# A change to a kernel

A Trainium2 kernel in Tile for eight cores. Each change is traced through the code before it is run; then its result is given, and at the end why.

## The inputs

From the reference program:

~~~python
D_MODEL = 2048
BATCH = 1
SEQ = 256
DEPTH = 2
N_MIXERS = 2
N_S5 = (DEPTH + 1) // 2
N_CONV = DEPTH // 2
S5_GROUP = 16
S5_GROUPS = D_MODEL // S5_GROUP
S5_STATE = 64
S5_CHUNK = 128
DT_MIN = 1e-3
DT_MAX = 1e-1
CONV_WIDTH = 31
D_FF = ((8 * D_MODEL + 3 * 256 - 1) // (3 * 256)) * 256
ALPHA = (2 * DEPTH) ** 0.25
BETA = (8 * DEPTH) ** -0.25
LN_EPS = 1e-5
N_MOD = 6
kernel_name = 'hybrid_s5_conformer_conv_deepnorm_adaln'
_drawn_inputs = setup_float32
def setup_float32(seed: int = 0) -> dict:
    key = jax.random.key(0)
    ks = jax.random.split(key, 24)
    f32 = jnp.float32
    D, G, P, I, F, W = D_MODEL, S5_GROUPS, S5_STATE, S5_GROUP, D_FF, CONV_WIDTH
    nrm = lambda k, shape, s: jax.random.normal(k, shape, f32) * s
    n_idx = jnp.arange(P, dtype=f32)
    return {
        'x': nrm(ks[0], (BATCH, SEQ, D), 1.0),
        'c': nrm(ks[1], (BATCH, D), 1.0),
        'ada_w': nrm(ks[2], (DEPTH, D, N_MOD * D), 0.1 * D ** -0.5),
        'ada_b': nrm(ks[3], (DEPTH, N_MOD * D), 0.01),
        'ln_g': 1.0 + nrm(ks[4], (DEPTH, 2, D), 0.01),
        'ln_b': nrm(ks[5], (DEPTH, 2, D), 0.01),
        's5_lam_re': -0.5 + nrm(ks[6], (N_S5, G, P), 0.01),
        's5_lam_im': math.pi * n_idx + nrm(ks[7], (N_S5, G, P), 0.01),
        's5_log_dt': jax.random.uniform(ks[8], (N_S5, G), f32, math.log(DT_MIN), math.log(DT_MAX)),
        's5_b_re': nrm(ks[9], (N_S5, G, P, I), (2 * I) ** -0.5),
        's5_b_im': nrm(ks[10], (N_S5, G, P, I), (2 * I) ** -0.5),
        's5_c_re': nrm(ks[11], (N_S5, G, I, P), (2 * P) ** -0.5),
        's5_c_im': nrm(ks[12], (N_S5, G, I, P), (2 * P) ** -0.5),
        's5_d': nrm(ks[13], (N_S5, D), 1.0),
        's5_w_glu': nrm(ks[14], (N_S5, D, 2 * D), BETA * D ** -0.5),
        'cv_w_pw1': nrm(ks[15], (N_CONV, D, 2 * D), D ** -0.5),
        'cv_w_dw': nrm(ks[16], (N_CONV, W, D), W ** -0.5),
        'cv_b_dw': nrm(ks[17], (N_CONV, D), 0.01),
        'cv_norm_g': 1.0 + nrm(ks[18], (N_CONV, D), 0.01),
        'cv_norm_b': nrm(ks[19], (N_CONV, D), 0.01),
        'cv_w_pw2': nrm(ks[20], (N_CONV, D, D), BETA * D ** -0.5),
        'ffn_w_gu': nrm(ks[21], (DEPTH, D, 2 * F), D ** -0.5),
        'ffn_w_down': nrm(ks[22], (DEPTH, F, D), BETA * F ** -0.5),
    }
def setup_float32(seed=0):
    import zlib
    import numpy as np
    out = dict(_drawn_inputs(seed))
    spreads = {}
    factors = {'ada_b': 6.92,
     'ln_g': 2.769,
     'ln_b': 2.701,
     's5_lam_re': 64.0,
     's5_lam_im': 64.0,
     's5_log_dt': 64.0,
     's5_b_re': 64.0,
     's5_b_im': 64.0,
     's5_c_re': 64.0,
     's5_c_im': 64.0,
     'cv_b_dw': 8.0,
     'cv_norm_g': 64.0,
     'cv_norm_b': 64.0}
    for name, (base, spread) in spreads.items():
        noise = np.random.default_rng([zlib.crc32(name.encode()), seed]).standard_normal(out[name].shape)
        drawn = base * np.exp(spread * noise) if base else spread * noise
        out[name] = __import__('jax').numpy.asarray(drawn.astype(out[name].dtype))
    for name, factor in factors.items():
        out[name] = (out[name] * factor).astype(out[name].dtype)
    return out
def setup_inputs():
    return {k: jnp.asarray(v).astype(jnp.bfloat16) for k, v in setup_float32(0).items()}
~~~

## The kernel

This version passes the check below. Parts that the changes do not touch are left out, as marked.

~~~python
import math
from concourse import bass, mybir
BF = mybir.dt.bfloat16
F32 = mybir.dt.float32
I32 = mybir.dt.int32
I16 = mybir.dt.int16
ALU = mybir.AluOpType
ACTF = mybir.ActivationFunctionType
AX = mybir.AxisListType
GROUPS = [list(range(8))]
CORES = ("core_a", "core_b", "hbm")
D = 2048
# ... lines 13 to 15 left out
W = 31
# ... lines 17 to 36 left out
def kernel(tc, ins, outs):
    from contextlib import ExitStack
    with ExitStack() as es:
        _kernel(tc, ins, outs, es)
def _kernel(tc, ins, outs, es):
    nc = tc.nc
    V, S, G, PE, SP = nc.vector, nc.scalar, nc.gpsimd, nc.tensor, nc.sync
    sync_dep = mybir.DependencyInfo(mybir.DependencyClass.Sync, mybir.DependencyReason.DATA)
    cpool = es.enter_context(tc.sbuf_pool(name="const", bufs=1))
    spool = es.enter_context(tc.sbuf_pool(name="scr", bufs=1))
    wpool = es.enter_context(tc.sbuf_pool(name="wts", bufs=1))
    psum = es.enter_context(tc.psum_pool(name="ps", bufs=1))
    def ct(shape, dt, name):
        return cpool.tile(shape, dt, name=name, tag=name)
    def st(shape, dt, tag, bufs=2):
        return spool.tile(shape, dt, name=tag, tag=tag, bufs=bufs)
    def mmps(shape=(128, 512), dt=F32):
        return psum.tile(list(shape), dt, name="mm", tag="mm", bufs=6)
    def auxps(shape=(128, 512), dt=F32):
        return psum.tile(list(shape), dt, name="aux", tag="aux", bufs=2)
    pid = SP.partition_id()
    identf = ct([128, 128], F32, "identf")
    G.memset(identf[:], 0.0)
    G.affine_select(out=identf[:], in_=identf[:], compare_op=ALU.not_equal, fill=1.0, base=0, pattern=[[-1, 128]], channel_multiplier=1)
    ident = ct([128, 128], BF, "ident")
    V.tensor_copy(ident[:], identf[:])
    NK = 41
    kvi = ct([128, NK], F32, "kvi")
    G.iota(kvi[:, 0:9], [[1, 9]], base=0, channel_multiplier=0, allow_small_or_imprecise_dtypes=True)
    G.iota(kvi[:, 9:41], [[8, 32]], base=0, channel_multiplier=0, allow_small_or_imprecise_dtypes=True)
    vrow = ct([128, 128], BF, "vrow")
# ... lines 68 to 85 stand in the diff
    lamrow = ct([8, 2, 128], BF, "lamrow")
    S.dma_start(out=lamrow[:, 0, :], in_=ins["s5_lam_re"][0].rearrange("(a e) p -> a (e p)", e=2))
    S.dma_start(out=lamrow[:, 1, :], in_=ins["s5_lam_im"][0].rearrange("(a e) p -> a (e p)", e=2))
    dtrow = ct([8, 2], BF, "dtrow")
    S.dma_start(out=dtrow[:], in_=ins["s5_log_dt"][0].rearrange("(a e) -> a e", e=2))
    braw = ct([128, 2, 8, 16], BF, "braw")
    S.dma_start(out=braw[:, 0], in_=ins["s5_b_re"][0].rearrange("(a e) p i -> (e p) a i", e=2))
    S.dma_start(out=braw[:, 1], in_=ins["s5_b_im"][0].rearrange("(a e) p i -> (e p) a i", e=2))
    craw = ct([128, 2, 2, 2, 64], BF, "craw")
    for ri, nm in enumerate(("s5_c_re", "s5_c_im")):
        src = ins[nm][0].rearrange("(h g) o p -> (g o) h p", h=2)
        S.dma_start(out=craw[:, ri, :, 0, :], in_=src)
    xtok = ct([128, 2, 256], BF, "xtok")
    S.dma_start(out=xtok[:], in_=ins["x"][0].rearrange("(b p) n -> p b n", p=128))
    OFF = {}
    o = 24
    for nm, n in (("s5_d", 2), ("ln_g", 8), ("ln_b", 8), ("cv_b_dw", 2), ("cv_w_dw", 62), ("cv_norm_g", 2), ("cv_norm_b", 2)):
        OFF[nm] = o
        o += n
    def load_vrow():
        own = bass.ds(pid * 256, 256)
        SP.dma_start(out=vrow[0:24, :], in_=ins["ada_b"].rearrange("l (m n) -> (l m) n", m=6)[:, own].rearrange("a (j n) -> a j n", n=128))
        G.dma_start(out=vrow[24:26, :], in_=ins["s5_d"].rearrange("l (j n) -> (l j) n", n=128))
        for nm in ("ln_g", "ln_b"):
            SP.dma_start(out=vrow[OFF[nm] : OFF[nm] + 8, :], in_=ins[nm].rearrange("l t n -> (l t) n")[:, own].rearrange("a (j n) -> a j n", n=128))
# ... lines 111 to 118 stand in the diff
        for q in range(2):
            t = slot()[:, 0:2048].rearrange("p (k n) -> p k n", k=8)
            for e in range(2):
                wload(t[:, 4 * e : 4 * e + 4], src[:, 8 * q + 4 * e : 8 * q + 4 * e + 4, :])
            ts.append(t)
        return lambda k, c: ts[k // 8][:, k % 8, 128 * c : 128 * c + 128]
    def load_ada(l, m):
        return load_mat(ins["ada_w"][l, :, bass.ds(pid * 256 + m * 2048, 256)])
    def load_cols(w, off):
        return load_mat(w[:, bass.ds(pid * 256 + off, 256)])
    def load_gu(l):
        ts = []
        for q in range(8):
            t = slot()[:, 0:2816].rearrange("p (k n) -> p k n", k=2)
            for gv in range(2):
                src = ins["ffn_w_gu"][l, 256 * q : 256 * q + 256, bass.ds(pid * FL + gv * FF, FL)]
                wload(t[:, :, gv * FL : gv * FL + FL], src.rearrange("(k p) n -> p k n", p=128))
            ts.append(t)
        return ts
    def load_down(l):
        ts = []
        for q in range(4):
            t = slot()
            w = ins["ffn_w_down"][l, :, 512 * q : 512 * q + 512]
            for a, b in ((0, 3), (3, 5)):
                wload(t[:, 512 * a : 512 * b].rearrange("p (k n) -> p k n", k=b - a), w[64 + 128 * a : 64 + 128 * b].rearrange("(k p) n -> p k n", p=128))
            wload(t[64:128, 2560:3072], w[0:64, :])
            ts.append(t)
        return ts
    w_sc = load_ada(0, 1)
    load_vrow()
    nrow = ct([32, 128], BF, "nrow")
    for i, nm in enumerate(("cv_norm_g", "cv_norm_b")):
        G.dma_start(out=nrow[16 * i : 16 * i + 16, :], in_=ins[nm][0].rearrange("(k n) -> k n", n=128))
    w_sh = load_ada(0, 0)
    w_gt = load_ada(0, 2)
    ps = auxps()
    PE.matmul(ps[:, 0:16], lhsT=crow[:], rhs=ident[0:16, 0:16], start=True, stop=True)
    cth = ct([128, 16], F32, "cth")
    S.activation(cth[:], ps[:, 0:16], ACTF.Tanh, scale=0.5)
    ch = ct([128, 16], F32, "ch")
    V.tensor_scalar(out=ch[:], in0=ps[:, 0:16], scalar1=0.5, scalar2=None, op0=ALU.mult)
    cact = ct([128, 16], BF, "cact")
    V.scalar_tensor_tensor(out=cact[:], in0=cth[:], scalar=1.0, in1=ch[:], op0=ALU.add, op1=ALU.mult)
    ldt = ct([8, 2, 64], BF, "ldt")
    V.tensor_copy(ldt[:], dtrow[:].unsqueeze(2).broadcast_to([8, 2, 64]))
    ps = auxps()
    PE.matmul(ps[:, 0:8], lhsT=lamrow[:, 0, :], rhs=ident[0:8, 0:8], start=True, stop=True)
    PE.matmul(ps[:, 8:16], lhsT=lamrow[:, 1, :], rhs=ident[0:8, 0:8], start=True, stop=True)
    PE.matmul(ps[:, 16:24], lhsT=ldt[:].rearrange("a e p -> a (e p)"), rhs=ident[0:8, 0:8], start=True, stop=True)
# ... lines 169 to 171 left out
    S.activation(dt[:], ps[:, 16:24], ACTF.Exp)
    lrt = ct([128, 2, 8], F32, "lrt")
    V.tensor_tensor(out=lrt[:], in0=lam[:], in1=dt[:].unsqueeze(1).broadcast_to([128, 2, 8]), op=ALU.mult)
# ... lines 175 to 178 left out
    CW2 = 2 * math.pi - CW1
    PI_ = 3.1415925
    def tables_a(a, b):
# ... lines 182 to 184 left out
        V.tensor_tensor(out=angr[:, k], in0=lrt[:, 0, :].unsqueeze(1).broadcast_to(sh_), in1=kb, op=ALU.mult)
        S.activation(Emag[:, k], angr[:, k], ACTF.Exp)
        V.tensor_tensor(out=ang[:, k], in0=lrt[:, 1, :].unsqueeze(1).broadcast_to(sh_), in1=kb, op=ALU.mult)
        V.tensor_scalar(out=nr[:, k], in0=ang[:, k], scalar1=1.0 / (2 * math.pi), scalar2=MAGIC, op0=ALU.mult, op1=ALU.add)
        V.tensor_scalar(out=nr[:, k], in0=nr[:, k], scalar1=MAGIC, scalar2=None, op0=ALU.subtract)
        V.scalar_tensor_tensor(out=ang[:, k], in0=nr[:, k], scalar=-CW1, in1=ang[:, k], op0=ALU.mult, op1=ALU.add)
        V.scalar_tensor_tensor(out=ang[:, k], in0=nr[:, k], scalar=-CW2, in1=ang[:, k], op0=ALU.mult, op1=ALU.add)
        V.tensor_scalar(out=ang[:, k], in0=ang[:, k], scalar1=PI_, scalar2=-PI_, op0=ALU.min, op1=ALU.max)
    def tables_b(a, b):
        k = slice(a, b)
        S.activation(sn[:, k], ang[:, k], ACTF.Sin)
        S.activation(cs[:, k], ang[:, k], ACTF.Sin, scale=0.5)
        S.activation(cs[:, k], cs[:, k], ACTF.Square)
        V.tensor_scalar(out=cs[:, k], in0=cs[:, k], scalar1=-2.0, scalar2=1.0, op0=ALU.mult, op1=ALU.add)
# ... lines 199 to 201 left out
    V.tensor_tensor(out=pw[:, 0], in0=Emag[:, 0:9, :], in1=cs[:, 0:9, :], op=ALU.mult)
    V.tensor_tensor(out=pw[:, 1], in0=Emag[:, 0:9, :], in1=sn[:, 0:9, :], op=ALU.mult)
    pwx = st([128, 2, 9, 8, 16], BF, "gz1", 1)
    S.copy(pwx[:, 0], pw[:, 0].unsqueeze(3).broadcast_to([128, 9, 8, 16]))
    G.tensor_copy(pwx[:, 1], pw[:, 1].unsqueeze(3).broadcast_to([128, 9, 8, 16]))
    den = ct([128, 2, 8], F32, "den")
    V.tensor_tensor(out=den[:], in0=lam[:], in1=lam[:], op=ALU.mult)
    rden = ct([128, 8], F32, "rden")
    V.tensor_tensor(out=rden[:], in0=den[:, 0], in1=den[:, 1], op=ALU.add)
    V.reciprocal(rden[:], rden[:])
    rl = ct([128, 2, 8], F32, "rl")
    V.tensor_tensor(out=rl[:], in0=lam[:], in1=rden[:].unsqueeze(1).broadcast_to([128, 2, 8]), op=ALU.mult)
    am1 = ct([128, 8], F32, "am1")
    V.tensor_scalar(out=am1[:], in0=pw[:, 0, 1, :], scalar1=1.0, scalar2=None, op0=ALU.subtract)
# ... lines 216 to 218 left out
    V.tensor_tensor(out=cf[:, 0], in0=am1[:], in1=rl[:, 0], op=ALU.mult)
    V.tensor_tensor(out=tcf[:, 0], in0=ai1, in1=rl[:, 1], op=ALU.mult)
    V.tensor_tensor(out=cf[:, 1], in0=ai1, in1=rl[:, 0], op=ALU.mult)
    V.tensor_tensor(out=tcf[:, 1], in0=am1[:], in1=rl[:, 1], op=ALU.mult)
    V.tensor_tensor(out=cf[:, 0], in0=cf[:, 0], in1=tcf[:, 0], op=ALU.add)
    V.tensor_tensor(out=cf[:, 1], in0=cf[:, 1], in1=tcf[:, 1], op=ALU.subtract)
# ... lines 225 to 229 left out
    V.tensor_tensor(out=tB[0][:], in0=braw[:, 0], in1=cr_, op=ALU.mult)
    V.tensor_tensor(out=tB[1][:], in0=braw[:, 1], in1=ci_, op=ALU.mult)
    V.tensor_tensor(out=tB[2][:], in0=braw[:, 1], in1=cr_, op=ALU.mult)
    V.tensor_tensor(out=tB[3][:], in0=braw[:, 0], in1=ci_, op=ALU.mult)
    V.tensor_tensor(out=Bb[:, 0], in0=tB[0][:], in1=tB[1][:], op=ALU.subtract)
    V.tensor_tensor(out=Bb[:, 1], in0=tB[2][:], in1=tB[3][:], op=ALU.add)
    sZ = [128, 8, 8, 16]
    def pbc(ri, k0):
# ... lines 238 to 251 stand in the diff
    ps = auxps((128, 2, 2, 128), BF)
    for ri in range(2):
        for h in range(2):
            PE.transpose(ps[:, ri, h, :], craw[:, ri, h].rearrange("p d q -> p (d q)"), ident[:])
    for ri in range(2):
        for e in range(2):
            pp = slice(64 * e, 64 * e + 64)
            src = ps[pp, ri].rearrange("p h (a e o) -> p (h a) e o", a=4, e=2)[:, :, e, :]
            V.tensor_copy(Cc[pp, ri], src)
            V.tensor_scalar(out=Cp[pp, ri, :, e], in0=src, scalar1=1.0 - 2.0 * ri, scalar2=None, op0=ALU.mult)
    ps = auxps()
    PE.matmul(ps[:, 0:128], lhsT=vrow[:], rhs=ident[:], start=True, stop=True)
    vec = ct([128, 128], F32, "vec")
    S.copy(vec[:], ps[:, 0:128])
    ps = auxps()
    PE.matmul(ps[:, 0:32], lhsT=nrow[:], rhs=ident[0:32, 0:32], start=True, stop=True)
    cvn = ct([128, 2, 16], F32, "cvn")
    V.tensor_copy(cvn[:], ps[:, 0:32].rearrange("p (a k) -> p a k", a=2))
    def vcol(nm, idx=0):
        return vec[:, OFF[nm] + 2 * idx : OFF[nm] + 2 * idx + 2]
    mods = [ct([128, 6, 2], F32, f"mod{l}") for l in range(2)]
    def gemv(l, m, w):
        ps = auxps()
        for j in range(2):
            for k in range(16):
                PE.matmul(ps[:, j : j + 1], lhsT=w(k, j), rhs=cact[:, k : k + 1], start=(k == 0), stop=(k == 15))
        V.tensor_tensor(out=mods[l][:, m, :], in0=ps[:, 0:2], in1=vec[:, 12 * l + 2 * m : 12 * l + 2 * m + 2], op=ALU.add)
        return mods[l][:, m, :]
    def plus1(t, name, scale=1.0):
        r = ct([128, 2], F32, name)
        V.tensor_scalar(out=r[:], in0=t, scalar1=1.0, scalar2=scale, op0=ALU.add, op1=ALU.mult)
        return r
    def gb(l, which, sc1, sh, name):
        g = ct([128, 2], F32, name + "g")
        b = ct([128, 2], F32, name + "b")
        V.tensor_tensor(out=g[:], in0=vcol("ln_g", 2 * l + which), in1=sc1[:], op=ALU.mult)
        V.tensor_tensor(out=b[:], in0=vcol("ln_b", 2 * l + which), in1=sc1[:], op=ALU.mult)
        V.tensor_tensor(out=b[:], in0=b[:], in1=sh, op=ALU.add)
        return g, b
    H = 128
    FM = 264
# ... lines 293 to 304 stand in the diff
        sq = st([128, 2, H], F32, "sq")
        S.activation(sq[:], z, ACTF.Square)
        return sq
    def stats_mm(z, sq, dst):
# ... lines 309 to 335 stand in the diff
        dg = st([128, 2, H], F32, "dg")
        V.tensor_scalar(out=dg[:, 0, :], in0=identf[:], scalar1=y[:], scalar2=None, op0=ALU.mult)
        V.tensor_scalar(out=dg[:, 1, :], in0=identf[:], scalar1=nm[:], scalar2=None, op0=ALU.mult)
        ps = auxps()
        PE.matmul(ps[:, 0:256], lhsT=onesf[:], rhs=dg[:].rearrange("p a t -> p (a t)"), start=True, stop=True)
        ab = st([128, 2, H], dt_, "ab" if dt_ == F32 else "abb", 2)
        S.copy(ab[:], ps[:, 0:256].rearrange("p (a t) -> p a t", a=2))
        return ab
    def new_msg(gp, bp, hf):
        msg = st([128, FM], I16, "msg")
        if hf == 0:
            m = msg[:, 0:260].bitcast(BF).rearrange("p (j n) -> p j n", j=2)
            V.tensor_copy(m[:, :, 128], gp[:])
            V.tensor_copy(m[:, :, 129], bp[:])
        else:
            V.memset(msg[:, 0:260].rearrange("p (j n) -> p j n", j=2)[:, :, 128:130], 0)
        return msg
    def fill_msg(msg, z, gp):
        for j in range(2):
            V.tensor_scalar(out=msg[:, 130 * j : 130 * j + 128].bitcast(BF), in0=z[:, j, :], scalar1=gp[:, j : j + 1], scalar2=None, op0=ALU.mult)
    def mstat(t):
        return t[..., 260:264].bitcast(F32)
    def zk(zall, hf, k):
        r, j = divmod(k, 2)
        n = 130 if hf == 0 else 128
        return zall[:, r, 130 * j : 130 * j + n].bitcast(BF)
    def ztiles():
        return [st([128, 8, FM], I16, f"gz{h}", 1) for h in range(2)]
    def ytiles():
        return [st([128, 8, 256], BF, f"gy{h}", 1) for h in range(2)]
# ... lines 366 to 368 left out
        V.tensor_scalar(out=g[:], in0=vcol("ln_g", 2 * l + which), scalar1=ALPHA, scalar2=None, op0=ALU.mult)
        V.tensor_scalar(out=b[:], in0=vcol("ln_b", 2 * l + which), scalar1=ALPHA, scalar2=None, op0=ALU.mult)
        return g, b
    def ln_own(z, ab, g, b):
        sh_ = [128, 2, H]
        t = st(sh_, F32, "lnt")
        ax = st(sh_, F32, "ax")
        V.tensor_tensor(out=t[:], in0=z[:], in1=ab[:, 0, :].unsqueeze(1).broadcast_to(sh_), op=ALU.mult)
        V.tensor_tensor(out=t[:], in0=t[:], in1=ab[:, 1, :].unsqueeze(1).broadcast_to(sh_), op=ALU.add)
        for j in range(2):
            S.activation(ax[:, j, :], t[:, j, :], ACTF.Identity, scale=g[:, j : j + 1], bias=b[:, j : j + 1])
        return ax
    def fold2(ps, ab, ex):
        sh_ = [128, 2, H]
        t = st(sh_, F32, "ft", 3)
        V.tensor_tensor(out=t[:], in0=ps[:, :, 0:128], in1=ab[:, 0, :].unsqueeze(1).broadcast_to(sh_), op=ALU.mult)
        for q in range(2):
            V.scalar_tensor_tensor(out=t[:, q, :], in0=ab[:, 1, :], scalar=ex[:, q, 0:1], in1=t[:, q, :], op0=ALU.mult, op1=ALU.add)
        return t
    def exb(l, n):
# ... lines 389 to 406 stand in the diff
            def gu_tile(i):
                p = pair_ps()
                if i < 5:
                    for gv in range(2):
                        c0 = gv * (FL + 64) + 128 * i
                        for k in range(16):
                            PE.matmul(p[:, gv, 0:n], lhsT=gu[k // 2][:, k % 2, c0 : c0 + 128], rhs=zk(zall[hf], hf, k), start=(k == 0), stop=(k == 15))
                else:
                    for k in range(16):
                        PE.matmul(p[:, 0, 0:n], lhsT=gu[k // 2][:, k % 2, 640:768], rhs=zk(zall[hf], hf, k), start=(k == 0), stop=(k == 15))
                return p
            def epi(i, p):
                if hf == 0:
                    if i < 5:
                        V.tensor_copy(ex[:, i], p[:, :, 128:130])
                    else:
                        V.tensor_copy(ex[:, 5, 0], p[:, 0, 128:130])
                if i < 5:
                    t = fold2(p, ab, ex[:, i])
                    S.activation(sg[0:64, i], t[64:128, 0, :], ACTF.Silu, bias=ex[64:128, i, 0, 1:2])
                    S.activation(sg[64:128, (i - 1) % 6], t[0:64, 0, :], ACTF.Silu, bias=ex[0:64, i, 0, 1:2])
                    tvs[i] = t[:, 1, :]
                    if i == 0:
                        V.scalar_tensor_tensor(out=hid[64:128, 5, :], in0=tvs[5][64:128], scalar=ex[64:128, 5, 0, 1:2], in1=sg[64:128, 5], op0=ALU.add, op1=ALU.mult)
                    for c in [i - 1] * (i > 0) + [4] * (i == 4):
                        V.scalar_tensor_tensor(out=hid[:, c, :], in0=tvs[c], scalar=ex[:, c, 1, 1:2], in1=sg[:, c], op0=ALU.add, op1=ALU.mult)
                else:
                    t = st([128, H], F32, "ftm")
                    V.tensor_tensor(out=t[:], in0=p[:, 0, 0:128], in1=ab[:, 0, :], op=ALU.mult)
                    V.scalar_tensor_tensor(out=t[:], in0=ab[:, 1, :], scalar=ex[:, 5, 0, 0:1], in1=t[:], op0=ALU.mult, op1=ALU.add)
# ... lines 437 to 471 stand in the diff
            PE.matmul(p[:, 0:256], lhsT=ident[:], rhs=pin[:, r, :], start=(r == 0), stop=(r == 7))
        z = st([128, 2, H], F32, "z", 3)
        for j in range(2):
            V.scalar_tensor_tensor(out=z[:, j, :], in0=p[:, 128 * j : 128 * j + 128], scalar=gtf1[:, j : j + 1], in1=ax[:, j, :], op0=ALU.mult, op1=ALU.add)
        return z
    sc = gemv(0, 1, w_sc)
    sc1 = plus1(sc, "sc1_0")
    sh = gemv(0, 0, w_sh)
    ps = auxps((128, 2, 256), BF)
    for j in range(2):
        for tb in range(2):
            PE.transpose(ps[:, j, 128 * tb : 128 * tb + 128], xtok[:, tb, 128 * j : 128 * j + 128], ident[:])
    xT = ct([128, 2, 256], BF, "xT")
    S.copy(xT[:], ps[:])
    u32 = ct([128, 2, 256], F32, "u32")
    ub = ct([128, 2, 256], BF, "ub")
    for j in range(2):
        S.activation(u32[:, j, :], xT[:, j, :], ACTF.Identity, scale=sc1[:, j : j + 1], bias=sh[:, j : j + 1])
        V.tensor_scalar(out=ub[:, j, :], in0=xT[:, j, :], scalar1=sc1[:, j : j + 1], scalar2=sh[:, j : j + 1], op0=ALU.mult, op1=ALU.add)
    ax0 = ct([128, 2, 256], F32, "ax0")
    S.mul(ax0[:], xT[:], ALPHA)
    cmul(Zp, 0, Bb)
# ... lines 494 to 499 left out
    for h in range(2):
        wt = st([128, 2, 8, 128], BF, "pout", 2)
        for ri in range(2):
            ps = mmps((128, 8, 128), BF)
            for k in range(8):
                PE.transpose(ps[:, k, :], Zp[:, ri, k, 4 * h : 4 * h + 4].rearrange("p a e i -> p (a e i)"), ident[:])
            if ri == 0:
                V.tensor_copy(wt[:, ri], ps[:])
            else:
                S.copy(wt[:, ri], ps[:])
        WinT.append(wt)
    ubv = ub[:].rearrange("p j (c s) -> p j c s", s=T8)
    sps = [mmps((128, 2, 2, NC_)) for _ in range(4)]
    for h in range(2):
        for ri in range(2):
            for s in range(T8):
                for g4 in range(4):
                    pp = slice(32 * g4, 32 * g4 + 32)
                    PE.matmul(sps[g4][:, h, ri, :], lhsT=WinT[h][pp, ri, T8 - 1 - s, :], rhs=ubv[pp, h, :, s], start=(s == 0), stop=(s == T8 - 1))
    Ssb = st([128, 2, 8, NC_], F32, "Ssb", 1)
    for g4 in range(4):
        dst = Ssb[:].rearrange("p r (h g) c -> p g h r c", g=4)[:, g4]
        if g4 % 2 == 0:
            V.tensor_copy(dst, sps[g4][:])
        else:
            S.copy(dst, sps[g4][:])
    psM = auxps()
    psMv = psM[:].rearrange("p (h k o) -> p h k o", h=2, k=8)
    for gp in range(8):
        h, g4 = divmod(gp, 4)
        for k in range(8):
            for ri in range(2):
                PE.matmul(
                    psMv[32 * g4 : 32 * g4 + 32, h, k, :],
                    lhsT=Zp[:, ri, k, gp].rearrange("p e i -> p (e i)"),
                    rhs=Cp[:, ri, gp].rearrange("p e o -> p (e o)"),
                    start=(ri == 0), stop=(ri == 1),
# ... lines 537 to 541 left out
    V.tensor_tensor(out=r1[:], in0=Ssb[:, 0], in1=cosT, op=ALU.mult)
    G.tensor_tensor(out=r2[:], in0=Ssb[:, 1], in1=sinT, op=ALU.mult)
    V.tensor_tensor(out=r3[:], in0=Ssb[:, 1], in1=cosT, op=ALU.mult)
    G.tensor_tensor(out=r4[:], in0=Ssb[:, 0], in1=sinT, op=ALU.mult)
    V.tensor_tensor(out=r1[:], in0=r1[:], in1=r2[:], op=ALU.add)
    V.tensor_tensor(out=r3[:], in0=r3[:], in1=r4[:], op=ALU.subtract)
    Gs = st([128, 2, 8, NC_], F32, "Gs", 1)
    fl = lambda t: t.rearrange("p a c -> p (a c)")
    V.tensor_tensor_scan(out=fl(Gs[:, 0]), data0=fl(rho[:]), data1=fl(r1[:]), initial=0.0, op0=ALU.mult, op1=ALU.add)
    V.tensor_tensor_scan(out=fl(Gs[:, 1]), data0=fl(rho[:]), data1=fl(r3[:]), initial=0.0, op0=ALU.mult, op1=ALU.add)
    q1, q2, q3, q4 = (st(sR, F32, "rr", 4) for i in range(4))
    V.tensor_tensor(out=q1[:], in0=Gs[:, 0], in1=cosT, op=ALU.mult)
    G.tensor_tensor(out=q4[:], in0=Gs[:, 0], in1=sinT, op=ALU.mult)
    V.tensor_tensor(out=q2[:], in0=Gs[:, 1], in1=sinT, op=ALU.mult)
    G.tensor_tensor(out=q3[:], in0=Gs[:, 1], in1=cosT, op=ALU.mult)
    Hb = ct([128, 2, 8, NC_], BF, "Hb")
    V.tensor_tensor(out=Hb[:, 0], in0=q1[:], in1=q2[:], op=ALU.subtract)
    V.scalar_tensor_tensor(out=Hb[:, 1], in0=q3[:], scalar=-1.0, in1=q4[:], op0=ALU.mult, op1=ALU.subtract)
    Mbd = st([128, 2, 8, 128], BF, "gz0", 1)
    G.memset(Mbd[:], 0.0)
    G.memset(ZC[:, 1], 0.0)
    for g4 in range(4):
# ... lines 564 to 570 stand in the diff
    glu_v = load_cols(ins["s5_w_glu"][0], 0)
    glu_g = load_cols(ins["s5_w_glu"][0], 2048)
    w_shf = load_ada(0, 3)
    yt = ytiles()
    X = Exchange(yt)
    ysend = ct([128, 2, 256], BF, "ysend")
    for h in range(2):
        py = mmps()
        pyv = py[:, 0:256].rearrange("p (c s) -> p c s", s=T8)
        for k in range(T8):
            PE.matmul(pyv[:, :, k:T8], lhsT=Mbd[:, h, k, :], rhs=ubv[:, h, :, 0 : T8 - k], start=(k == 0), stop=False, skip_group_check=True)
        for j in range(T8):
            for ri in range(2):
                for g4 in range(4):
                    gp = 4 * h + g4
                    PE.matmul(
                        pyv[32 * g4 : 32 * g4 + 32, 1:NC_, j],
                        lhsT=CW[:, ri, j, gp].rearrange("p e o -> p (e o)"),
                        rhs=Hb[:, ri, gp, 0 : NC_ - 1],
                        start=False, stop=(j == T8 - 1 and ri == 1), skip_group_check=True,
                    )
        y = st([128, 256], F32, "ft", 3)
        V.scalar_tensor_tensor(out=y[:], in0=u32[:, h, :], scalar=vcol("s5_d")[:, h : h + 1], in1=py[:, 0:256], op0=ALU.mult, op1=ALU.add)
        S.activation(ysend[:, h, :], y[:], ACTF.Gelu_apprx_tanh)
        X.send(h, ysend[:, h, :])
    X.close()
    sh = gemv(0, 3, w_shf)
    g1, b1 = gb(0, 0, plus1(sc, "sc1_0f"), sh, "gb0f")
    glu = [[pair_ps(128) for j in range(2)] for hf in range(2)]
    def glu_mm(hf, j, jj, first, last):
        for q, w in enumerate((glu_v, glu_g)):
            for r in range(8):
                PE.matmul(glu[hf][j][:, q, :], lhsT=w(2 * r + jj, j), rhs=yt[jj][:, r, 128 * hf : 128 * hf + 128], start=(first and r == 0 and q == 0), stop=(last and r == 7), skip_group_check=True)
    zall = ztiles()
    zs, msgs, sqs = [], [], []
    def glu_epi(hf):
        z = st([128, 2, H], F32, "z", 3)
        for j in range(2):
            p = glu[hf][j]
            th = st([128, H], F32, "th")
            S.activation(th[:], p[:, 1, :], ACTF.Tanh, scale=0.5)
            V.scalar_tensor_tensor(out=th[:], in0=th[:], scalar=1.0, in1=p[:, 0, :], op0=ALU.add, op1=ALU.mult)
            V.scalar_tensor_tensor(out=z[:, j, :], in0=th[:], scalar=hg[:, j : j + 1], in1=ax0[:, j, 128 * hf : 128 * hf + 128], op0=ALU.mult, op1=ALU.add)
        zs.append(z)
    def pre_send(hf, z, gp, bp):
        sq = square_of(z[:])
        msg = new_msg(gp, bp, hf)
        fill_msg(msg, z, gp)
        stats_mm(z[:], sq, mstat(msg[:]))
        return msg
    for hf in range(2):
        for j in range(2):
            glu_mm(hf, j, 0, True, False)
    X = Exchange(zall)
    glu_mm(0, 0, 1, False, True)
    glu_mm(0, 1, 1, False, True)
# ... lines 627 to 698 stand in the diff
    axs = []
    for hf in range(2):
        cv = st([128, 2, H], F32, "cv")
        cmsg = new_msg(None, None, 1)
        pc = mmps()
        for j in range(2):
            for t in range(W):
                PE.matmul(pc[:, 128 * j : 128 * j + 128], lhsT=diag[:, j, t, :], rhs=vpad[:, j, 128 * hf + t : 128 * hf + t + 128], start=(t == 0), stop=(t == W - 1))
        for j in range(2):
            S.activation(cv[:, j, :], pc[:, 128 * j : 128 * j + 128], ACTF.Identity, bias=vcol("cv_b_dw")[:, j : j + 1])
# ... lines 709 to 731 stand in the diff
        s4 = [128, 8, 2, H]
        a4 = act.rearrange("p (r j) n -> p r j n", j=2)
        for c in range(4):
            rr = slice(2 * c, 2 * c + 2)
            s4 = [128, 2, 2, H]
            V.tensor_tensor(out=a4[:, rr], in0=src[:, rr, :, 0:128], in1=ab[:, 0, :].unsqueeze(1).unsqueeze(1).broadcast_to(s4), op=ALU.mult)
# ... lines 738 to 767 stand in the diff
        msg = st([128, FM], I16, "msg")
        V.memset(msg[:, 256:260], 0)
        ps = auxps((128, 256), BF)
        for j in range(2):
# ... lines 772 to 781 stand in the diff
            S.activation(ot[:, rr], fin[hf][:, rr, 0:256].bitcast(BF), ACTF.Identity, scale=y[:], bias=nm[:])
            gv = lambda i: gbo[:, i, 1024 * c : 1024 * c + 1024].rearrange("p (r n) -> p r n", n=256)
            V.tensor_tensor(out=ot[:, rr], in0=ot[:, rr], in1=gv(0), op=ALU.mult)
            V.tensor_tensor(out=ot[:, rr], in0=ot[:, rr], in1=gv(1), op=ALU.add)
            SP.dma_start(out=outs[0][0, 128 * hf : 128 * hf + 128, 1024 * c : 1024 * c + 1024].rearrange("p (r n) -> p r n", n=256), in_=ot[:, rr])
~~~

## The check

Each version is built for the chip and then run in the instruction-level simulator with its race detector on. The run must end, and the outputs must be finite and agree with the reference within bounds. A version can fail by a data race, a semaphore race, a deadlock, NaN or inf, wrong values, a read of memory that it has not written, or a refusal by the build. The simulator fills memory that was never written with NaN and refuses most reads of bytes that still belong to an earlier tile. Tile gives a tile its slot at its first write; tiles of one tag take their slots in the order in which the code first writes them, while other ready work may be reordered; a deadlock over slots is found when the kernel is built.

## Change 1, to the kernel above

~~~diff
--- before.py
+++ after.py
@@ -68,18 +68,27 @@
     V.memset(vrow[:], 0.0)
     onesf = ct([128, 128], F32, "onesf")
     V.memset(onesf[:], 1.0)
+    invd = ct([128, 1], F32, "invd")
+    V.memset(invd[:], 1.0 / D)
+    mhalf = ct([128, 1], F32, "mhalf")
+    V.memset(mhalf[:], -0.5)
     ZC = st([128, 2, 2, 8, 8, 2, 16], BF, "big16", 1)
     G.memset(ZC[:, 0], 0.0)
     Zp, CW = ZC[:, 0], ZC[:, 1]
     Cp = ct([128, 2, 8, 2, 16], BF, "Cp")
     V.memset(Cp[:], 0.0)
     hist = []
-    DEPTH = 4
+    AHEAD = 700 * 1024
     def wload(out, in_):
         d = SP.dma_start(out=out, in_=in_)
-        if len(hist) >= DEPTH:
-            tc.add_manual_dep(d.ins, hist[-DEPTH].ins.name, sync_dep, reason="dma queue depth")
-        hist.append(d)
+        size = 2 * math.prod(out.shape)
+        ahead = 0
+        for prev, n in reversed(hist):
+            if ahead >= AHEAD:
+                tc.add_manual_dep(d.ins, prev.ins.name, sync_dep, reason="dma queue depth")
+                break
+            ahead += n
+        hist.append((d, size))
         return d
     crow = ct([16, 128], BF, "crow")
     S.dma_start(out=crow[:], in_=ins["c"][0].rearrange("(k p) -> k p", p=128))
@@ -111,8 +120,13 @@
         G.dma_start(out=vrow[OFF["cv_b_dw"] : OFF["cv_b_dw"] + 2, :], in_=ins["cv_b_dw"].rearrange("l (j n) -> (l j) n", n=128))
         G.dma_start(out=vrow[OFF["cv_w_dw"] : OFF["cv_w_dw"] + 62, :], in_=ins["cv_w_dw"].rearrange("l t (j n) -> (l t j) n", n=128))
     SLOTS = 16
-    def slot(p=128):
-        return wpool.tile([128, 3072], BF, name="w", tag="w", bufs=SLOTS)
+    nslot = [0]
+    def slot():
+        t = wpool.tile([128, 3072], BF, name="w", tag="w", bufs=SLOTS)
+        if nslot[0] < SLOTS:
+            V.memset(t[0:64, 2560:3072], 0.0)
+        nslot[0] += 1
+        return t
     def load_mat(src):
         ts = []
         src = src.rearrange("(k p) n -> p k n", p=128)
@@ -238,14 +252,15 @@
         return pwx[:, ri, k0 : k0 + 8]
     def xbc(t):
         return t.unsqueeze(1).broadcast_to(sZ)
-    def cmul(dst, pk, x, ris=(0, 1)):
-        for ri in ris:
+    def cmul(dst, pk, x, engs=(V, V)):
+        for ri in range(2):
+            E = engs[ri]
             two = st([128, 2, 8, 8, 16], BF, f"gy{ri}", 1)
-            V.tensor_tensor(out=two[:, 0], in0=pbc(0, pk), in1=xbc(x[:, ri]), op=ALU.mult)
-            V.tensor_tensor(out=two[:, 1], in0=pbc(1, pk), in1=xbc(x[:, 1 - ri]), op=ALU.mult)
+            E.tensor_tensor(out=two[:, 0], in0=pbc(0, pk), in1=xbc(x[:, ri]), op=ALU.mult)
+            E.tensor_tensor(out=two[:, 1], in0=pbc(1, pk), in1=xbc(x[:, 1 - ri]), op=ALU.mult)
             for e in range(2):
                 pp = slice(64 * e, 64 * e + 64)
-                V.tensor_tensor(out=dst[pp, ri, :, :, e].rearrange("p k a i -> p (k a) i"), in0=two[pp, 0].rearrange("p k a i -> p (k a) i"), in1=two[pp, 1].rearrange("p k a i -> p (k a) i"), op=ALU.subtract if ri == 0 else ALU.add)
+                E.tensor_tensor(out=dst[pp, ri, :, :, e].rearrange("p k a i -> p (k a) i"), in0=two[pp, 0].rearrange("p k a i -> p (k a) i"), in1=two[pp, 1].rearrange("p k a i -> p (k a) i"), op=ALU.subtract if ri == 0 else ALU.add)
     Cc = ct([128, 2, 8, 16], BF, "Cc")
     for ri in range(2):
         V.tensor_copy(craw[:, ri, :, 1, :], craw[:, ri, :, 0, :])
@@ -293,12 +308,17 @@
     class Exchange:
         def __init__(self, tiles):
             self.t = tiles
+            self.inc = {}
             self.cm = tc.collective(replica_groups=GROUPS, shared_outs=[t[:] for t in tiles], sems=len(tiles))
             self.cc = self.cm.__enter__()
-        def send(self, i, in_, pattern="R p f -> S p R f"):
+        def trigger(self, i, in_, pattern="R p f -> S p R f"):
             kw = {"repeat": pattern} if pattern.startswith("R p f") else {"rearrange": pattern}
-            inc = self.cc.remote_dma_broadcast_einops(self.t[i][:], in_, remote_sem=self.cc.sems[i], **kw)
-            self.cc.wait_inc(self.cc.sems[i], inc, acquire=[self.t[i][:]])
+            self.inc[i] = self.cc.remote_dma_broadcast_einops(self.t[i][:], in_, remote_sem=self.cc.sems[i], **kw)
+        def wait(self, i):
+            self.cc.wait_inc(self.cc.sems[i], self.inc[i], acquire=[self.t[i][:]])
+        def send(self, i, in_):
+            self.trigger(i, in_)
+            self.wait(i)
         def close(self):
             self.cm.__exit__(None, None, None)
     def square_of(z):
@@ -309,27 +329,18 @@
         ps = auxps()
         for q, t in enumerate((z, sq[:])):
             for j in range(2):
-                PE.matmul(ps[:, q : q + 1], lhsT=t[:, j, :], rhs=onesf[:, 0:1], start=(j == 0), stop=(j == 1))
+                PE.matmul(ps[:, q : q + 1], lhsT=t[:, j, :], rhs=invd[:], start=(j == 0), stop=(j == 1))
         V.tensor_copy(dst, ps[:, 0:2])
     def token_stats(all_f32):
-        s = st([128, 2], F32, "ssum")
-        V.tensor_reduce(out=s[:], in_=all_f32.rearrange("p r f -> p f r"), axis=AX.X, op=ALU.add)
         mq = st([128, 2], F32, "smq")
-        V.tensor_scalar(out=mq[:], in0=s[:], scalar1=1.0 / D, scalar2=None, op0=ALU.mult)
+        V.tensor_reduce(out=mq[:], in_=all_f32.rearrange("p r f -> p f r"), axis=AX.X, op=ALU.add)
         w = st([128, 1], F32, "nw")
-        hw = st([128, 1], F32, "nhw")
         y = st([128, 1], F32, "ny")
-        t = st([128, 1], F32, "nt")
         nm = st([128, 1], F32, "snm")
         V.scalar_tensor_tensor(out=w[:], in0=mq[:, 0:1], scalar=mq[:, 0:1], in1=mq[:, 1:2], op0=ALU.mult, op1=ALU.subtract)
         V.tensor_scalar(out=w[:], in0=w[:], scalar1=-1.0, scalar2=0.0, op0=ALU.mult, op1=ALU.max)
         V.tensor_scalar(out=w[:], in0=w[:], scalar1=EPS, scalar2=None, op0=ALU.add)
-        V.tensor_scalar(out=t[:].bitcast(I32), in0=w[:].bitcast(I32), scalar1=1, scalar2=None, op0=ALU.arith_shift_right)
-        V.tensor_scalar(out=hw[:], in0=w[:], scalar1=-0.5, scalar2=None, op0=ALU.mult)
-        V.tensor_scalar(out=y[:].bitcast(I32), in0=t[:].bitcast(I32), scalar1=-1.0, scalar2=1597463007.0, op0=ALU.mult, op1=ALU.add)
-        for _ in range(3):
-            V.scalar_tensor_tensor(out=t[:], in0=y[:], scalar=hw[:], in1=y[:], op0=ALU.mult, op1=ALU.mult)
-            V.scalar_tensor_tensor(out=y[:], in0=t[:], scalar=1.5, in1=y[:], op0=ALU.add, op1=ALU.mult)
+        G.tensor_tensor(out=y[:], in0=w[:], in1=mhalf[:], op=ALU.pow)
         V.scalar_tensor_tensor(out=nm[:], in0=mq[:, 0:1], scalar=-1.0, in1=y[:], op0=ALU.mult, op1=ALU.mult)
         return y, nm
     def spread(y, nm, dt_=F32):
@@ -389,18 +400,17 @@
         return ct([128, n, 2, 2], F32, l)
     def pair_ps(w=130):
         return mmps()[:, 0 : 2 * w].rearrange("p (q n) -> p q n", q=2)
-    def ffn(l, zall, z_in, gtf1, gl, fill, fill2):
+    def ffn(l, zall, sts, z_in, fill, out_stage):
         gu = load_gu(l)
         dn = load_down(l)
         ga, ba = alpha_gb(l, 0, f"f{l}")
         ex = exb(f"fex{l}", 6)
         abs_, hids = [], []
-        pin = ytiles()
-        X = Exchange(pin)
         for hf in range(2):
             n = 130 if hf == 0 else 128
             hid = st([128, 6, H], BF, "hid", 2)
             hids.append(hid)
+            G.memset(hid[0:64, 5, :], 0.0)
             sg = st([128, 6, H], BF, "sg", 2)
             tvs = {}
             ab = None
@@ -437,35 +447,44 @@
                     S.activation(sg[64:128, 4], t[0:64], ACTF.Silu, bias=ex[0:64, 5, 0, 1:2])
                     tvs[5] = t
             p0 = gu_tile(5)
-            y, nm = token_stats(mstat(zall[hf]))
             p1 = gu_tile(0)
-            ab = spread(y, nm)
+            ab = spread(*sts[hf])
             abs_.append(ab)
             epi(5, p0)
             epi(0, p1)
             for i in range(1, 5):
                 epi(i, gu_tile(i))
         axs = [ln_own(z_in[hf], abs_[hf], ga, ba) for hf in range(2)]
-        for f in fill:
-            f()
-        for hf in range(2):
+        pin, out = ytiles(), ztiles()
+        X = Exchange(pin + out)
+        def down(hf):
             pout = st([128, 8, 2, H], BF, "pout", 2)
             for q in range(4):
                 p = mmps()
                 for a in range(4):
                     for k in range(6):
-                        lo = 0 if k < 5 else 64
-                        PE.matmul(p[:, 128 * a : 128 * a + 128], lhsT=dn[q][lo:128, 512 * k + 128 * a : 512 * k + 128 * a + 128], rhs=hids[hf][lo:128, k, :], start=(k == 0), stop=(k == 5))
+                        PE.matmul(p[:, 128 * a : 128 * a + 128], lhsT=dn[q][:, 512 * k + 128 * a : 512 * k + 128 * a + 128], rhs=hids[hf][:, k, :], start=(k == 0), stop=(k == 5))
                 dst = pout[:, 2 * q : 2 * q + 2].rearrange("p r j t -> p (r j t)")
                 if q % 2 == 0:
                     V.tensor_copy(dst, p[:])
                 else:
                     S.copy(dst, p[:])
-            X.send(hf, pout[:].rearrange("p r j t -> p r (j t)"), "R p S f -> S p R f")
+            X.trigger(hf, pout[:].rearrange("p r j t -> p r (j t)"), "R p S f -> S p R f")
+        for f in fill:
+            f()
+        down(0)
+        down(1)
+        X.wait(0)
+        zs = [out_stage(0, X, out, pin[0], axs[0])]
+        X.wait(1)
+        zs.append(out_stage(1, X, out, pin[1], axs[1]))
+        X.wait(2)
+        s0 = token_stats(mstat(out[0]))
+        X.trigger(3, zs[1][1][:])
+        X.wait(3)
         X.close()
-        for f in fill2:
-            f()
-        return pin, axs
+        s1 = token_stats(mstat(out[1]))
+        return out, [s0, s1], [z[0] for z in zs]
     def collect(pin, ax, gtf1):
         p = mmps()
         for r in range(8):
@@ -564,7 +583,7 @@
         pp = slice(32 * g4, 32 * g4 + 32)
         S.copy(Mbd[pp, :, :, 32 * g4 : 32 * g4 + 32].rearrange("p h k o -> p (h k) o"),
                psMv[pp].rearrange("p h k o -> p (h k) o"))
-    cmul(CW, 1, Cc)
+    cmul(CW, 1, Cc, (V, G))
     gt = gemv(0, 2, w_gt)
     hg = plus1(gt, "hg0", 0.5)
     sc = gemv(0, 4, load_ada(0, 4))
@@ -627,72 +646,74 @@
     glu_epi(0)
     glu_mm(1, 0, 1, False, True)
     msg = pre_send(0, zs[0], g1, b1)
-    X.send(0, msg[:])
+    X.trigger(0, msg[:])
     glu_mm(1, 1, 1, False, True)
     glu_epi(1)
     gtf = gemv(0, 5, load_ada(0, 5))
     gt1 = plus1(gtf, "gt1_0f")
     msg = pre_send(1, zs[1], g1, b1)
+    X.wait(0)
+    sts = [token_stats(mstat(zall[0]))]
     X.send(1, msg[:])
     X.close()
+    sts.append(token_stats(mstat(zall[1])))
     env = {}
     def mod_filler(l, m, name):
         def f():
             env[name] = gemv(l, m, load_ada(l, m))
         return f
-    pin, axs = ffn(0, zall, zs, gt1, None, [mod_filler(1, 1, "sc"), mod_filler(1, 0, "sh")], [])
-    g1, b1 = gb(0, 1, plus1(env["sc"], "sc1_1"), env["sh"], "gb1m")
     diag = st([128, 2, W, 128], BF, "big16", 1)
     for j in range(2):
         for t in range(W):
             col = OFF["cv_w_dw"] + 2 * t + j
-            V.tensor_scalar(out=diag[:, j, t, :], in0=ident[:], scalar1=vec[:, col : col + 1], scalar2=None, op0=ALU.mult)
+            G.tensor_scalar(out=diag[:, j, t, :], in0=ident[:], scalar1=vec[:, col : col + 1], scalar2=None, op0=ALU.mult)
     vpad = ct([128, 2, W - 1 + SEQ], BF, "vpad")
-    V.memset(vpad[:], 0.0)
-    def exchange_z(pin, axs, gt1, g1, b1, filler):
-        zall = ztiles()
-        X = Exchange(zall)
-        zs = []
-        for hf in range(2):
-            z = collect(pin[hf], axs[hf], gt1)
-            zs.append(z)
-            msg = pre_send(hf, z, g1, b1)
-            X.send(hf, msg[:])
-            filler(hf)
-        X.close()
-        return zall, zs
-    gt_w = {}
-    def fill_l1(hf):
+    G.memset(vpad[:], 0.0)
+    def out0(hf, X, out, pin, ax):
+        g1, b1 = env["gb"]
+        z = collect(pin, ax, gt1)
+        msg = pre_send(hf, z, g1, b1)
         if hf == 0:
-            gt_w["gt"] = gemv(1, 2, load_ada(1, 2))
-        else:
-            gt_w["scf"] = gemv(1, 4, load_ada(1, 4))
+            X.trigger(2, msg[:])
+        return z, msg
+    def fill0():
+        sc = gemv(1, 1, load_ada(1, 1))
+        sh = gemv(1, 0, load_ada(1, 0))
+        env["gb"] = gb(0, 1, plus1(sc, "sc1_1"), sh, "gb1m")
+    zall, sts, zs = ffn(0, zall, sts, zs, [fill0], out0)
+    gt = gemv(1, 2, load_ada(1, 2))
+    scf = gemv(1, 4, load_ada(1, 4))
     pw1 = [load_cols(ins["cv_w_pw1"][0], 0), load_cols(ins["cv_w_pw1"][0], 2048)]
-    zall, zs = exchange_z(pin, axs, gt1, g1, b1, fill_l1)
-    gt1 = plus1(gt_w["gt"], "gt1_1")
+    gt1 = plus1(gt, "gt1_1")
     ex = exb("pex", 2)
     hb = ct([128, 2], F32, "hb")
     abs_ = []
-    for hf in range(2):
+    def pw1_mm(hf, j):
         n = 130 if hf == 0 else 128
-        ab = None
-        for j in range(2):
-            p = pair_ps()
-            for q in range(2):
-                for k in range(16):
-                    PE.matmul(p[:, q, 0:n], lhsT=pw1[q](k, j), rhs=zk(zall[hf], hf, k), start=(k == 0), stop=(k == 15))
-            if ab is None:
-                ab = spread(*token_stats(mstat(zall[hf])))
-                abs_.append(ab)
-            if hf == 0:
-                V.tensor_copy(ex[:, j], p[:, :, 128:130])
-                V.tensor_scalar(out=hb[:, j : j + 1], in0=ex[:, j, 1, 1:2], scalar1=0.5, scalar2=None, op0=ALU.mult)
-            t = fold2(p, ab, ex[:, j])
-            th = st([128, H], F32, "th")
-            S.activation(th[:], t[:, 1, :], ACTF.Tanh, scale=0.5, bias=hb[:, j : j + 1])
-            V.tensor_scalar(out=th[:], in0=th[:], scalar1=0.5, scalar2=0.5, op0=ALU.mult, op1=ALU.add)
-            o = W - 1 + 128 * hf
-            V.scalar_tensor_tensor(out=vpad[:, j, o : o + 128], in0=t[:, 0, :], scalar=ex[:, j, 0, 1:2], in1=th[:], op0=ALU.add, op1=ALU.mult)
+        p = pair_ps()
+        for q in range(2):
+            for k in range(16):
+                PE.matmul(p[:, q, 0:n], lhsT=pw1[q](k, j), rhs=zk(zall[hf], hf, k), start=(k == 0), stop=(k == 15))
+        return p
+    def pw1_epi(hf, j, p):
+        ab = abs_[hf]
+        if hf == 0:
+            V.tensor_copy(ex[:, j], p[:, :, 128:130])
+            V.tensor_scalar(out=hb[:, j : j + 1], in0=ex[:, j, 1, 1:2], scalar1=0.5, scalar2=None, op0=ALU.mult)
+        t = fold2(p, ab, ex[:, j])
+        th = st([128, H], F32, "th")
+        S.activation(th[:], t[:, 1, :], ACTF.Tanh, scale=0.5, bias=hb[:, j : j + 1])
+        V.tensor_scalar(out=th[:], in0=th[:], scalar1=0.5, scalar2=0.5, op0=ALU.mult, op1=ALU.add)
+        o = W - 1 + 128 * hf
+        V.scalar_tensor_tensor(out=vpad[:, j, o : o + 128], in0=t[:, 0, :], scalar=ex[:, j, 0, 1:2], in1=th[:], op0=ALU.add, op1=ALU.mult)
+    pp0 = pw1_mm(0, 0)
+    abs_.append(spread(*sts[0]))
+    pw1_epi(0, 0, pp0)
+    pw1_epi(0, 1, pw1_mm(0, 1))
+    pp0 = pw1_mm(1, 0)
+    abs_.append(spread(*sts[1]))
+    pw1_epi(1, 0, pp0)
+    pw1_epi(1, 1, pw1_mm(1, 1))
     xa = alpha_gb(0, 1, "x2")
     ct_ = [st([128, 8, FM], I16, f"gz{h}", 1) for h in range(2)]
     X = Exchange(ct_)
@@ -709,23 +730,26 @@
         sq = square_of(cv[:])
         V.tensor_copy(cmsg[:, 0:260].bitcast(BF).rearrange("p (j n) -> p j n", j=2)[:, :, 0:128], cv[:])
         stats_mm(cv[:], sq, mstat(cmsg[:]))
-        X.send(hf, cmsg[:])
+        if hf == 1:
+            X.wait(0)
+            sts = [token_stats(mstat(ct_[0]))]
+        X.trigger(hf, cmsg[:])
         axs.append(ln_own(zs[hf], abs_[hf], *xa))
+    X.wait(1)
     X.close()
+    sts.append(token_stats(mstat(ct_[1])))
     w_shf = load_ada(1, 3)
     pw2 = load_mat(ins["cv_w_pw2"][0])
     shf = gemv(1, 3, w_shf)
     w_gtf = load_ada(1, 5)
-    g1, b1 = gb(1, 0, plus1(gt_w["scf"], "sc1_1f"), shf, "gb1f")
-    zall = None
+    g1, b1 = gb(1, 0, plus1(scf, "sc1_1f"), shf, "gb1f")
     cvt = ytiles()
     zs = []
     pz = []
     for hf in range(2):
-        y, nm = token_stats(mstat(ct_[hf]))
+        ab = spread(*sts[hf], BF)
         if hf == 0:
             gtf = gemv(1, 5, w_gtf)
-        ab = spread(y, nm, BF)
         sh_ = [128, 16, H]
         src = ct_[hf][:, :, 0:260].bitcast(BF).rearrange("p r (j n) -> p r j n", j=2)
         act = cvt[hf][:].rearrange("p r (j n) -> p (r j) n", j=2)
@@ -738,30 +762,32 @@
             V.tensor_tensor(out=a4[:, rr], in0=a4[:, rr], in1=ab[:, 1, :].unsqueeze(1).unsqueeze(1).broadcast_to(s4), op=ALU.add)
             for k in range(4 * c, 4 * c + 4):
                 S.activation(act[:, k, :], act[:, k, :], ACTF.Silu, scale=cvn[:, 0, k : k + 1], bias=cvn[:, 1, k : k + 1])
-        p = mmps()
-        for j in range(2):
-            for k in range(16):
-                PE.matmul(p[:, 128 * j : 128 * j + 128], lhsT=pw2(k, j), rhs=act[:, k, :], start=(k == 0 and j == 0), stop=(k == 15), skip_group_check=True)
+        p = [mmps(), mmps()]
+        for k in range(16):
+            for j in range(2):
+                PE.matmul(p[j][:, 0:128], lhsT=pw2(k, j), rhs=act[:, k, :], start=(k == 0), stop=(k == 15))
         pz.append(p)
     zall = ztiles()
     X = Exchange(zall)
     for hf in range(2):
         z = st([128, 2, H], F32, "z", 3)
         for j in range(2):
-            V.scalar_tensor_tensor(out=z[:, j, :], in0=pz[hf][:, 128 * j : 128 * j + 128], scalar=gt1[:, j : j + 1], in1=axs[hf][:, j, :], op0=ALU.mult, op1=ALU.add)
+            V.scalar_tensor_tensor(out=z[:, j, :], in0=pz[hf][j][:, 0:128], scalar=gt1[:, j : j + 1], in1=axs[hf][:, j, :], op0=ALU.mult, op1=ALU.add)
         zs.append(z)
         msg = pre_send(hf, z, g1, b1)
-        X.send(hf, msg[:])
+        if hf == 1:
+            X.wait(0)
+            sts = [token_stats(mstat(zall[0]))]
+        X.trigger(hf, msg[:])
+    X.wait(1)
     X.close()
+    sts.append(token_stats(mstat(zall[1])))
     gt1 = plus1(gtf, "gt1_1f")
-    pin, axs = ffn(1, zall, zs, gt1, None, [], [])
-    fin = [st([128, 8, FM], I16, f"gz{h}", 1) for h in range(2)]
-    X = Exchange(fin)
     gbo = st([128, 2, 2048], BF, "big16", 1)
     for i, nm_ in enumerate(("ln_g", "ln_b")):
         S.dma_start(out=gbo[:, i, :], in_=ins[nm_][1, 1:2, :].broadcast_to([128, 2048]))
-    for hf in range(2):
-        z = collect(pin[hf], axs[hf], gt1)
+    def out1(hf, X, out, pin, ax):
+        z = collect(pin, ax, gt1)
         sq = square_of(z[:])
         zb = st([128, 2, H], BF, "zb")
         V.tensor_copy(zb[:], z[:])
@@ -772,10 +798,12 @@
             PE.transpose(ps[:, 128 * j : 128 * j + 128], zb[:, j, :], ident[:])
         V.tensor_copy(msg[:, 0:256].bitcast(BF), ps[:])
         stats_mm(z[:], sq, mstat(msg[:]))
-        X.send(hf, msg[:])
-    X.close()
+        if hf == 0:
+            X.trigger(2, msg[:])
+        return z, msg
+    fin, sts, zs = ffn(1, zall, sts, zs, [], out1)
     for hf in range(2):
-        y, nm = token_stats(mstat(fin[hf]))
+        y, nm = sts[hf]
         ot = st([128, 8, 256], BF, "pout", 2)
         for c in range(2):
             rr = slice(4 * c, 4 * c + 4)
~~~

### Trace

1. Hunks in order.
 - Setup: adds `invd` and `mhalf` constants. `wload` throttles on bytes outstanding instead of a count of four.
 - `slot`: memsets `t[0:64, 2560:3072]` of a "w" tile while `nslot[0] < SLOTS`.
 - `cmul`: an engine per `ri`, tags gy0 and gy1.
 - `Exchange`: `send` split into `trigger` and `wait`, with `inc` kept per index.
 - `stats_mm` and `token_stats`: scale moved into the matmul, Newton steps replaced by `ALU.pow` on G.
 - `ffn`: `hid[0:64, 5, :]` memset, full-height k=5 matmul, one four-semaphore exchange over `pin + out`, the output stage called inside.
 - CW `cmul` on (V, G).
 - Middle hunks: diag and vpad move to G and earlier; `out0`, `fill0`, pw1 split in two functions.
 - Conv, pw2 and final stage: waits moved, pw2 in two mm tiles per half, `out1`.

2. `wload`. `hist` now holds pairs, and the loop unpacks `for prev, n in reversed(hist)`. A load_mat half has out shape [128, 4, 256], so size = 2·131072 = 262144 bytes. AHEAD = 716800. Three earlier loads give 786432, so the fourth-previous becomes the dependency. The first trip has an empty `hist` and no dependency. Each edge points to a load already traced, so this throttle forms no backward cycle in itself. Closed.

3. `cmul` with G. Operands are pwx, Cc, `two` and ZC, all SBUF tiles. The Trainium skill's GPSIMD page forbids PSUM to that engine, and none of these is PSUM. `two` for ri=1 is written by G over all 128 partitions, then read by G per half; Tile adds the waits. pwx is last read here and sits in gz1, before `ztiles()` takes gz1. Closed by `zall = ztiles()` standing after it.

4. Statistics. `rhs=invd[:]` is [128, 1] fp32 filled with 1/2048; the two matmuls per column give sums already divided by D. Summing eight ranks in `mq` yields mean and mean square, so `w` = mean² − mean square, negated and clipped, plus EPS. `pow` takes `w` and `mhalf`, both written SBUF [128, 1] fp32 tiles; w ≥ EPS, so the result is finite. Tags ny and snm have two buffers. Can a third pair be wanted while two are live? In `ffn`, `spread(*sts[hf])` consumes both old pairs before `s0` is made; in the conv the pw1 spreads do so before the new pairs. Closed.

5. Exchange in `ffn`. There are four tiles and four sems. pin[0] and pin[1] use sems 0 and 1; out[0] uses 2, out[1] uses 3. Order: trigger 0, trigger 1, wait 0, `out_stage(0)` triggers 2, wait 1, `out_stage(1)` builds its message, wait 2, trigger 3, wait 3. Each wait uses its own `inc[i]`, set by an earlier trigger on that index, so no wait shares a semaphore with another stream. out takes gz0 and gz1 from the incoming zall: the last reads of zall are `gu_tile` matmuls and earlier `token_stats`, both traced above `Exchange(pin + out)`. Likewise pin takes gy after yt or cvt has been read. No cycle appears from these lines.

6. Tags z, msg and ax. z has three buffers: in `ffn(0)` the two inputs are last read by `ln_own`, before `collect` makes new ones. msg has two: out messages 0 and 1 are live together, no third is demanded before trigger 3. Closed.

7. `out0` and `fill0`. `env["gb"]` is set by `fill0`, which runs in `for f in fill` before `out_stage`. `gt1` in `out0` is the closure's gt1_0f at the time of `ffn(0)`; in `out1` it is gt1_1f. `diag` takes big16 from ZC after the CW matmuls, and `vec` is already written. `G.memset(vpad[:], 0.0)` precedes the writes of `pw1_epi`. Closed.

8. `hid`. k=5 now uses all partitions. Rows 64 to 127 come from `hid[64:128, 5, :]` in `epi(0, ...)`; rows 0 to 63 come from the G memset. Both precede `down`. So the moving operand is fully written.

9. The stationary operand at k=5: `lhsT=dn[q][:, 512 * k + 128 * a : ...]` covers columns 2560 to 3071, now partitions 0 to 127. Who writes `dn[q][0:64, 2560:3072]`? In `load_down` the pairs (0, 3) and (3, 5) write columns 0:1536 and 1536:2560 on all partitions, and `wload(t[64:128, 2560:3072], w[0:64, :])` writes only the upper half. The remaining source is the memset in `slot`, which holds only for the first sixteen tiles.

10. Count the tiles by `slot()` calls, in printed order. `load_ada(0, 1)` takes 0–1, `load_ada(0, 0)` 2–3, `load_ada(0, 2)` 4–5, `load_ada(0, 4)` 6–7, glu_v 8–9, glu_g 10–11, `load_ada(0, 3)` 12–13, `load_ada(0, 5)` 14–15. `nslot[0]` is now 16. `load_gu(0)` takes 16–23 and `load_down(0)` takes 24–27. Any call in a left-out line could only raise these numbers. So for every dn tile `nslot[0] < SLOTS` is false and no memset is traced.

11. Does the earlier memset of the physical slot serve? With slots rotating, tile 24 would land where tile 8 (glu_v) lay: tile 8's memset left zeros at `[0:64, 2560:3072]`, and load_mat wrote only 0:2048. So the bytes would be finite, and multiplied by zeroed hid rows they would add nothing. NaN and wrong values are therefore not the expected symptom. But those bytes were written under the earlier tile's name. Tile 24 gets its slot at its first DMA write and never writes that region, so the bytes still belong to the earlier tile, and the check refuses such a read. Which of the slots is chosen does not matter, as every "w" slot was used by then.

12. Does the second layer differ? `load_down(1)` has later indices still, and its slot may carry gu data in columns 2560:2816, since `load_gu` writes `[:, 0:2816]`. The same read of another tile's bytes recurs, later.

13. Remaining places. pw2's `p = [mmps(), mmps()]` holds four mm buffers over two halves out of six, with one full accumulation group per tile. `gbo` takes big16 after the last diag matmul in conv. The extra SBUF is two [128, 1] constants, with several small tags removed. Nothing here comes ahead of step 11.

14. Weighing. The first failure expected is in `ffn(0)`, in `down(0)` at q=0, a=0, k=5: a matmul reads `dn[0][0:64, 2560:2688]`, never written by that tile. It is met on every schedule, since no traced instruction writes it. The author's design evidently relies on zeros persisting in a slot across tiles, which the simulator's ownership rule does not allow. Forecast: a refused read of another tile's data.

Verdict before the run: it reads memory that it has not written, or goes out of bounds (chance of passing: 8 in 100).

### Result

The version read memory that it had not written, or went out of bounds.

~~~text
concourse.bass_interp.WorkerFailure: Worker process crashed during simulation: 1 (exit code 1), 2 (exit code 1), 3 (exit code 1), 4 (exit code 1), 5 (exit code 1), 6 (exit code 1), 7 (exit code 1), 8 (exit code 1)
Worker 1 raised RuntimeError: Attempt to read data for sbuf tensor w_1376 (id: 133) accessed memory that's potentially conflicting with
- w_829 (line 125, id: 90)
(The other
~~~

## Trying a fix

Steps 9 to 11 found it. `w_1376` (id 133) is the reader, a "w" tile such as `dn[0]`. `w_829` (id 90, line 125, in `slot`) still owns bytes. The message is cut there. Each `load_down` tile must zero its own `[0:64, 2560:3072]`, keeping the full-height matmul.

~~~diff
--- before.py
+++ after.py
@@ -121,11 +121,6 @@
         G.dma_start(out=vrow[OFF["cv_w_dw"] : OFF["cv_w_dw"] + 62, :], in_=ins["cv_w_dw"].rearrange("l t (j n) -> (l t j) n", n=128))
     SLOTS = 16
-    nslot = [0]
     def slot():
-        t = wpool.tile([128, 3072], BF, name="w", tag="w", bufs=SLOTS)
-        if nslot[0] < SLOTS:
-            V.memset(t[0:64, 2560:3072], 0.0)
-        nslot[0] += 1
-        return t
+        return wpool.tile([128, 3072], BF, name="w", tag="w", bufs=SLOTS)
     def load_mat(src):
         ts = []
@@ -158,4 +153,5 @@
                 wload(t[:, 512 * a : 512 * b].rearrange("p (k n) -> p k n", k=b - a), w[64 + 128 * a : 64 + 128 * b].rearrange("(k p) n -> p k n", p=128))
             wload(t[64:128, 2560:3072], w[0:64, :])
+            V.memset(t[0:64, 2560:3072], 0.0)
             ts.append(t)
         return ts
~~~

All 3072 columns of each of the eight down tiles are now written on every partition before the k=5 matmul reads them, and the zeros meet zeroed `hid` rows. The first write of each tile stays a DMA, so slot order and space are unchanged. The memset touches no bytes of the loads. What remains is that the stopped run never reached the four-semaphore exchange or the later stages, where a race could have stayed hidden. Chance of passing: 83 in 100.

The patched version passed the check.

The run confirms that the eight `dn` tiles' own memsets end the refused read; the patched version was not run on a chip. The patch cures the fault and keeps the full-height k=5 matmul. It gives up the one-time clearing in `slot`, at the price of eight memsets on V that wait for their slots. Both hunks ran together, so the run does not prove that dropping the old clear was needed. The try's "The first write of each tile stays a DMA" holds for the eight down tiles; for the first sixteen tiles the first write was the memset in `slot`, and it becomes a DMA.

## Why change 1 failed

The deciding rule, stated under "The check" and shown by the message, is that the simulator refuses most reads of bytes last written under an earlier tile, whatever they hold. Before the change, `lhsT=dn[q][lo:128, ...]` with `lo` at 64 for k=5 kept the matmul off the half that `load_down` leaves unwritten.

By the code a chip would likely be unharmed (not run) if each of the first sixteen tiles took a slot of its own: the stale bytes are then zeros or finite `gu` weights, and `hid[0:64, 5, :]` is zero. In that case the patch changes no output value; it makes the zeros the reading tile's own. The memset in `slot` counts tiles, so a slot first taken by a later tile would never have been cleared.

The trace in hindsight. Step 9 decided it by asking who writes `dn[q][0:64, 2560:3072]`, and step 10's recount holds. Step 11's "would land where tile 8 (glu_v) lay" is a rotation guess; the message does not say which load made the earlier tile. The verdict did not need that guess: no write of the reading tile covers those bytes, so they belong to an earlier tile or were never written. Step 10 counted printed calls only and said that left-out ones could only raise the numbers. Step 6 names `ax` in its heading without testing it. The result settles step 11's question whether leftover zeros would be accepted: they are not. The message alone does not show where in the `w` tile the read fell; the patched version, whose only added write is `t[0:64, 2560:3072]` in `load_down`, places it there.

To carry over. When a partial matmul is widened to full height over zero padding, check that the padding is written under each tile that is read, not once per physical slot, since a rotated tile does not own the earlier tile's zeros.
